# A change to a kernel

A Trainium2 kernel in raw Bass. Each change is traced through the code before it is run; then its result is given, and at the end why.

## The inputs

From the reference program:

~~~python
D_MODEL = 1024
BATCH = 1
SEQ = 256
DEPTH = 2
HEAD_DIM = 64
A_HEADS = 8
B_HEADS = 4
C_HEADS = 4
A_WIDTH = A_HEADS * HEAD_DIM
B_WIDTH = B_HEADS * HEAD_DIM
C_WIDTH = C_HEADS * HEAD_DIM
MIX_WIDTH = A_WIDTH + B_WIDTH + C_WIDTH
MOBA_BLOCK = 256
MOBA_TOPK = 3
MOBA_QCHUNK = 128
RET_CHUNK = 256
MLSTM_CHUNK = 128
PAD_MULT = 256
CONV_K = 4
RMS_EPS = 1e-6
HEAD_NORM_EPS = 1e-5
ROPE_BASE = 10000.0
SPLIT_SIZES = [A_WIDTH] * 4 + [B_WIDTH] * 4 + [C_WIDTH] * 5 + [C_HEADS, C_HEADS]
N_IN = sum(SPLIT_SIZES)
DEPTH_2 = 1
GRID_W = 64
D_MIX = D_MODEL
N_Q_HEADS = 8
N_KV_HEADS = 2
GQA_GROUP = N_Q_HEADS // N_KV_HEADS
ATTN_W = N_Q_HEADS * HEAD_DIM
KV_W = N_KV_HEADS * HEAD_DIM
LRU_W = D_MIX - ATTN_W
LRU_BLOCKS = 8
LRU_BW = LRU_W // LRU_BLOCKS
LRU_C = 8.0
CONV_W = 4
CONV_PAD_L = 2
ROPE_THETA = 10000.0
ROPE_HALF = HEAD_DIM // 2
Q_BLOCK = 128
N_EXPERTS = 32
TOP_K = 4
D_FF = D_MODEL
SWIGLU_ALPHA = 1.702
SWIGLU_LIMIT = 7.0
MOE_BLOCK = 256
NORM_EPS = 1e-5
def setup_inputs(seed=0):
    out = dict(first_inputs(seed))
    for name, value in second_inputs(seed + 1).items():
        if name != "x":
            out[name + "_2"] = value
    return out
def setup_inputs(seed=0):
    import zlib
    import numpy as np
    out = dict(_drawn_inputs(seed))
    spreads = {}
    factors = {'b_gate_2': 8.0, 'b_up_2': 24.172, 'b_down_2': 8.0}
    for name, (base, spread) in spreads.items():
        noise = np.random.default_rng([zlib.crc32(name.encode()), seed]).standard_normal(out[name].shape)
        drawn = base * np.exp(spread * noise) if base else spread * noise
        out[name] = __import__('jax').numpy.asarray(drawn.astype(out[name].dtype))
    for name, factor in factors.items():
        out[name] = (out[name] * factor).astype(out[name].dtype)
    return out
~~~

## The kernel

This version passes the check below. Parts that the changes do not touch are left out, as marked.

~~~python
from contextlib import ExitStack
import numpy as np
import concourse.bass as bass
from concourse import mybir
F32 = mybir.dt.float32
BF16 = mybir.dt.bfloat16
I32 = mybir.dt.int32
U32 = mybir.dt.uint32
ALU = mybir.AluOpType
ACT = mybir.ActivationFunctionType
AX = mybir.AxisListType.X
P = 128
D = 1024
S = 256
TC = S // P
KC = D // P
HD = 64
DEPTH = 2
A_HEADS, B_HEADS, C_HEADS = 8, 4, 4
# ... lines 20 to 24 left out
E = 32
# ... lines 26 to 29 left out
CAUSAL = 3 * P
LRU_C, SWIGLU_ALPHA, SWIGLU_LIMIT = 8.0, 1.702, 7.0
RMS_EPS, HEAD_EPS, NORM_EPS = 1e-6, 1e-5, 1e-5
SCALE = HD ** -0.5
# ... lines 34 to 37 left out
BLOCK2_TURNS = 6
EXPERT_LOADS = [("w_gate_2", 0), ("w_up_2", 0), ("w_gate_2", 1), ("w_up_2", 1), ("w_down_2", 0), ("w_down_2", 1)]
# ... lines 40 to 47 stand in the diff
COL2 = {k: DEPTH * N_ROWS1 + v for k, v in
        {"norm1": 0, "conv_w": 8, "conv_b": 24, "ba": 28, "bi": 36, "lam": 44, "attn_g": 52, "lru_g": 56, "norm2": 60}.items()}
N_ROWS = DEPTH * N_ROWS1 + 68
# ... lines 51 to 95 left out
def build(nc, ins, out):
    consts_at = ins["consts_at"]
    ctx = ExitStack()
    with ctx:
        def sb(name, shape, dt=F32):
# ... lines 101 to 104 left out
        const = sb("const", [P, ins["consts"].shape[1]])
# ... lines 106 to 110 left out
        xn = sb("xn", [P, TC, D])
        hT = sb("hT", [P, KC, S])
        yT = hT
        rows = sb("rows", [P, P])
        cols_all = sb("cols_all", [P, P])
        cols = sb("cols", [P, 32])
        gb_all = sb("gb_all", [C_HEADS, DEPTH, 2])
        gb = sb("gb", [C_HEADS, 2])
        hw_all = sb("hw_all", [P, DEPTH, 2, 256])
        hw = sb("hw", [P, 2, 256])
        roww = sb("roww", [P, D])
        qkw = sb("qkw", [P, 2, HD])
        brout = sb("brout", [P, E])
        small = sb("small", [P, 256])
        wr = sb("wr", [P, KC, E])
        mem1 = sb("mem1", [P, 8 * S])
        mem2 = sb("mem2", [P, 4 * 260])
        mem3 = sb("mem3", [P, 8 * S])
# ... lines 129 to 131 left out
        vC = sb("vC", [P, TC, C_HEADS, HD + 1])
        cg = sb("cg", [P, TC, 264])
        vgB = sb("vgB", [P, TC, 512])
        agT = sb("agT", [P, 4, S])
        eg = sb("eg", [P, 4, S])
# ... lines 137 to 141 left out
        qkC = mem3[:, 4 * S:].rearrange("p (c s) -> p c s", c=4)
# ... lines 143 to 146 left out
        rw = mem5[0:C_HEADS, :].rearrange("p (r n) -> p r n", r=9)
# ... lines 148 to 150 left out
        eC = xn_flat[:, 1024:2048].rearrange("p (c n) -> p c n", c=TC)
# ... lines 152 to 171 left out
        def lam(i):
# ... lines 173 to 183 left out
        negL, rsum, rest = piece(TC), piece(TC), piece(TC)
# ... lines 185 to 195 left out
        bank = [ctx.enter_context(nc.psum_tensor(f"bank{i}", [P, 512], F32)) for i in range(8)]
        PJ, TR, SC = bank[0:4], bank[4:6], bank[6:8]
        LB = [bank[6], bank[7], bank[4], bank[5]]
        GB, UB, YB, XS, XTB, HTB, OB = bank[0], bank[1], bank[2], bank[3], bank[4], bank[5], bank[6:8]
        x_in, consts_in = sem("x_in"), sem("consts_in")
        ident_in = sem("ident_in")
        params_in, roww_in = sem("params_in"), sem("roww_in")
# ... lines 203 to 205 left out
        x_ready = sem("x_ready")
        xn_ready = sem("xn_ready")
        xw_ready = sem("xw_ready")
        tr_ready, tr_used = sem("tr_ready"), sem("tr_used")
        pj_ready, pj_used = sem("pj_ready"), sem("pj_used")
        sc_ready, sc_used = sem("sc_ready"), sem("sc_used")
        out_ready = sem("out_ready")
# ... lines 213 to 218 left out
        fills = sem("fills")
        dve_step = sem("dve_step")
# ... lines 221 to 229 left out
        class Steps:
            def __init__(self, eng, s, base=0):
                self.eng, self.s, self.base, self.n = eng, s, base, 0
            def go(self, i):
                i.then_inc(self.s, 1)
                self.n += 1
            def wait(self):
                self.eng.wait_ge(self.s, self.base + self.n)
# ... lines 238 to 249 stand in the diff
            def load_cols(slot, w, c0, n):
                load(slot, ring[:, slot, 0:KC * n].rearrange("p (k n) -> p k n", n=n),
                     w[:, c0:c0 + n].rearrange("(k p) n -> p k n", p=P))
            def slot_free(turn, l):
# ... lines 254 to 260 stand in the diff
            with sp.Fori(0, DEPTH) as l:
                w_in = ins["w_in"][bass.ds(l, 1)].rearrange("a k n -> (a k) n")
                w_out = ins["w_out"][bass.ds(l, 1)].rearrange("a k n -> (a k) n")
                for turn in range(LAYER_TURNS - 1):
                    slot_free(turn, l)
# ... lines 266 to 275 left out
            def load_expert(e, free):
                for turn, (name, h) in enumerate(EXPERT_LOADS):
                    free(turn)
                    src = ins[name][0, e, 512 * h:512 * h + 512, :]
                    load(turn, ring[:, turn, :], src.rearrange("a (p c) n -> p (a c n)", p=P))
            def free_of_block2(turn):
# ... lines 282 to 295 stand in the diff
        def _(pool):
            def load(dst, src, s):
                pool.dma_start(dst, src).then_inc(s, 16)
            load(wr[:, :, :], ins["w_router_2"][0].rearrange("(k p) n -> p k n", p=P), wr_in)
            load(roww[:, :], ins["final_norm_w"].partition_broadcast(P), roww_in)
            pool.memset(vC[:, :, :, HD:HD + 1], 1.0).then_inc(fills, 1)
            minus_half = small[:, 224:256]
            pool.memset(minus_half, -0.5).then_inc(fills, 1)
# ... lines 304 to 316 stand in the diff
                pow_count[0] += 1
                power(n, pow_count[0])
# ... lines 319 to 329 stand in the diff
            load(bias[0:E, 1, :], ins["b_up_2"][0], bias_in)
            load(bdown[:, :], ins["b_down_2"][0], bdown_in)
            power2(2)
            pool.wait_ge(xn_ready, DEPTH + 2)
            load(roww[:, :], ins["final_g_2"].partition_broadcast(P), roww_in)
            power2(2)
# ... lines 336 to 368 stand in the diff
                def unit(u):
                    act.wait_ge(pj_ready, l * PJ_L + (PJ_0 + u + 1))
                    return PJ[u % 4]
                def used(i):
                    i.then_inc(pj_used, 1)
                def arg(n):
                    act.wait_ge(act_arg, l * ARG_L + n)
                def result(i):
                    i.then_inc(act_res, 1)
                def softmax_exp(pair):
                    arg(5 + pair)
                    for h in (2 * pair, 2 * pair + 1):
                        for j, (a, b) in enumerate(((0, P), (P, CAUSAL))):
                            n = 2 * (h % 4) + j
# ... lines 383 to 389 stand in the diff
                    used(A(eC[:, c, 256:512], b[:, 0:256], ACT.Tanh, scale=0.5))
                for c in range(2):
                    b = unit(2 + c)
# ... lines 393 to 428 stand in the diff
                softmax_exp(2)
                for c in range(TC):
                    b = unit(16 + c)
                    A(vgB[:, c, :], b[:, :], ACT.Copy)
                    used(A(eB[:, c, :], b[:, 256:512], ACT.Tanh, scale=0.5))
# ... lines 434 to 438 left out
            def unit2(u):
                act.wait_ge(pj_ready, DEPTH * PJ_L + PJ_0 + u + 1)
                return PJ[u % 4]
            def used2(i):
                i.then_inc(pj_used, 1)
            act.wait_ge(lru_w_zero, 1)
            for g, name in enumerate(("lru_wa_2", "lru_wi_2")):
                for d in range(2):
# ... lines 447 to 454 stand in the diff
            A(lam(3), lam(2), ACT.Ln).then_inc(act_res, 1)
            for c in range(2):
                b = unit2(c)
                used2(A(lraw[:, 2 * c:2 * c + 2, 2:2 + S], b[:, :].rearrange("p (c s) -> p c s", c=2), ACT.Copy))
# ... lines 459 to 471 left out
            for d in range(2):
                arg2()
                A(decay2[d][:, :, :], gate[d][0][:, :, :], ACT.Exp)
                A(gate[d][0][:, :, :], gate[d][0][:, :, :], ACT.Tanh).then_inc(act_res, 1)
# ... lines 476 to 479 left out
            for d in range(2):
                arg2()
                A(gate[d][0][:, :, :], gate[d][0][:, :, :], ACT.Sqrt, scale=-1.0).then_inc(act_res, 1)
# ... lines 483 to 485 left out
            for pair in range(4):
                arg2()
                for j in range(2):
                    for c in range(TC):
                        n = 2 * j + c
                        i = A(p2[:, 2 * (pair % 2) + j, S * c:S * (c + 1)], SC[j][:, S * c:S * (c + 1)], ACT.Exp,
                              scale=SCALE, bias=neg2[:, 4 * (pair % 2) + n:4 * (pair % 2) + n + 1],
                              accum_out=sum2[:, 4 * (pair % 2) + n:4 * (pair % 2) + n + 1])
                i.then_inc(act_res, 1)
# ... lines 495 to 501 stand in the diff
            i.then_inc(act_res, 1)
            act.sem_inc(ex["y_out"], 1)
# ... lines 504 to 506 left out
            A(as_chunks(xs_sb), by_chunk(XS[:, :]), ACT.Copy).then_inc(ex["xs_out"], 1)
            act.wait_ge(count_ready, 2)
            with act.Fori(0, E) as e:
                first = act.value_load(n_before[0:1, bass.ds(e, 1)], min_val=0, max_val=16)
                more = act.value_load(n_more[0:1, bass.ds(e, 1)], min_val=0, max_val=3)
                with act.If(more > 0):
                    with act.Fori(0, more) as b:
# ... lines 514 to 517 left out
                        A(as_chunks(xs_sb), by_chunk(XS[:, :]), ACT.Copy).then_inc(ex["act"], 1)
                        dve_at(3)
                        A(tanh_g, g_sb, ACT.Tanh, scale=SWIGLU_ALPHA / 2).then_inc(ex["act"], 1)
                        pe_at(4)
                        A(hT_sb, HTB[:, :], ACT.Copy).then_inc(ex["act"], 1)
                        pe_at(5)
                        A(yx_sb, YB[:, :], ACT.Copy).then_inc(ex["act"], 1)
                act.wait_ge(ex["gc"], e + 1)
                A(tanh_g, g_sb, ACT.Tanh, scale=SWIGLU_ALPHA / 2).then_inc(ex["eg"], 1)
                act.wait_ge(ex["xs"], e + 2)
                A(as_chunks(xs_sb), by_chunk(XS[:, :]), ACT.Copy).then_inc(ex["xs_out"], 1)
                act.wait_ge(ex["ht"], e + 1)
                A(hT_sb, HTB[:, :], ACT.Copy).then_inc(ex["ht_out"], 1)
# ... lines 531 to 537 stand in the diff
            tp = nc.tensor.transpose
# ... lines 539 to 556 left out
            pe.sem_inc(pj_ready, PJ_0)
            pe.sem_inc(out_ready, OUT_0)
            pe.wait_ge(params_in, 16 * N_PARAM_LOADS)
            pe.wait_ge(ident_in, 16)
            tp(TR[1][:, 0:N_ROWS], rows[0:N_ROWS, :], ident[0:N_ROWS, 0:N_ROWS]).then_inc(tr_ready, 1)
            with pe.Fori(0, DEPTH) as l:
                def pj(u):
                    if u >= 4:
                        pe.wait_ge(pj_used, l * PJ_L + (u - 3))
# ... lines 566 to 598 left out
                def a_out(pair):
                    b = sc([14, 17, 24, 25][pair])
                    pe.wait_ge(tr_used, l * TR_L + [9, 11, 13, 16][pair])
                    for kc in range(2):
                        for j in range(2):
                            h = 2 * pair + j
                            src = probT[:, j, 0:S] if kc == 0 else probT[:, j, S:CAUSAL]
# ... lines 606 to 619 left out
                pe.wait_ge(pj_used, l * PJ_L + 2)
# ... lines 621 to 629 left out
                pe.wait_ge(consts_in, 16)
# ... lines 631 to 645 left out
                for h in range(C_HEADS):
                    causal_scores(sc(2 + h), qkC[:, 2 + h // 2, :], qkC[:, h // 2, :], HD * (h % 2)).then_inc(sc_ready, 1)
                pe.wait_ge(pj_used, l * PJ_L + 8)
                a_scores(0)
                group(5, "tok")
                pe.wait_ge(pj_used, l * PJ_L + 10)
                pe.wait_ge(sc_used, l * SC_L + 6)
                for c in range(TC):
                    b = sc(8 + c)
                    for h in range(C_HEADS):
                        o = b[:, (HD + 1) * h:(HD + 1) * (h + 1)]
                        lhs = [wC[:, h, 0:P]] if c == 0 else [wC[:, h, P:S], wC[:, h, S:CAUSAL]]
# ... lines 658 to 692 left out
                for c in range(TC):
                    for h in range(B_HEADS):
                        o = b[:, 256 * c + HD * h:256 * c + HD * (h + 1)]
                        lhs = [sB[:, h, 0:P]] if c == 0 else [sB[:, h, P:S], sB[:, h, S:CAUSAL]]
                        for s, w in enumerate(lhs):
                            i = mm(o, w, vgB[:, s, HD * h:HD * (h + 1)], start=(s == 0), stop=(s == len(lhs) - 1),
                                   skip_group_check=True)
                i.then_inc(sc_ready, 1)
                pe.wait_ge(pj_used, l * PJ_L + 18)
# ... lines 702 to 712 stand in the diff
                pe.wait_ge(sc_used, l * SC_L + 26)
                for k in range(4):
                    out_rows(k, agT[:, k, :])
                pe.wait_ge(yB_ready, l + 1)
                b = tr(15)
                for k in range(2):
                    for c in range(TC):
# ... lines 720 to 727 stand in the diff
                tr_n[0] += 1
                return TR[tr_n[0] % 2]
            def pj2(u):
                if u >= 4:
                    pe.wait_ge(pj_used, DEPTH * PJ_L + u - 3)
                return PJ[u % 4]
            def turn_tokens(s, ready, src):
                pe.wait_ge(s, ready)
                for u in range(4):
                    b = tr2()
                    for k in (2 * u, 2 * u + 1):
                        for c in range(TC):
                            o = S * (k - 2 * u) + P * c
                            i = tp(b[:, o:o + P], src[:, c, P * k:P * (k + 1)], ident)
                    i.then_inc(tr_ready, 1)
                pe.wait_ge(tr_used, tr_n[0])
# ... lines 744 to 801 left out
            def attn_rows(ks, first):
                pe.wait_ge(y2_ready, 1 if first else 2)
# ... lines 804 to 820 left out
            pe.wait_ge(pj_used, DEPTH * PJ_L + 16)
# ... lines 822 to 825 left out
            attn_rows((1, 3), False).then_inc(out_ready, 1)
# ... lines 827 to 835 left out
            for n, (c, h) in enumerate(((0, 0), (0, 1), (1, 0), (1, 1))):
                if n == 2:
                    pe.wait_ge(tr_used, tr_n[0])
# ... lines 839 to 845 stand in the diff
                    i = mm(PJ[0][:, E * c:E * (c + 1)], hT[:, k, P * c:P * (c + 1)], wr[:, k, :],
                           start=(k == 0), stop=(k == KC - 1), skip_group_check=True)
            i.then_inc(out_ready, 1)
# ... lines 849 to 854 left out
            mm(PJ[1][:, 2 * E:3 * E], ones, mask[:, 1, :], start=False, stop=True, skip_group_check=True).then_inc(out_ready, 1)
# ... lines 856 to 868 left out
            i.then_inc(out_ready, 1)
# ... lines 870 to 908 left out
            with pe.Fori(0, E) as e:
                first = pe.value_load(n_before[0:1, bass.ds(e, 1)], min_val=0, max_val=16)
# ... lines 911 to 945 left out
                for turn in range(4):
                    weights(turn)
                    product((GB, UB)[turn % 2], turn, chunked(xT), turn // 2, False).then_inc(w_used, 1)
# ... lines 949 to 972 left out
        def _(v):
# ... lines 974 to 986 stand in the diff
                    v.wait_ge(act_res, l * RES_L + n)
# ... lines 988 to 997 left out
                def gated(out, tanh, z):
                    return stt(out=out, in0=tanh, scalar=1.0, in1=z, op0=ALU.add, op1=ALU.mult)
                def head_norm(w, gate, nth, ready):
# ... lines 1001 to 1007 left out
                    ts(small[:, 0:8], s, 1.0 / HD, HEAD_EPS, ALU.mult, ALU.add).then_inc(pow_arg, 1)
                    st.do(tt(flat, flat, w.unsqueeze(1).to_broadcast([P, TC, 256]), ALU.mult))
                    st.do(tt(flat, flat, gate, ALU.mult))
                    v.wait_ge(pow_res, l * POW_L + nth)
                    stt(out=yBC, in0=yBC, scalar=0.5, in1=bc(small[:, 32:40], HD), op0=ALU.mult,
                        op1=ALU.mult).then_inc(ready, 1)
# ... lines 1014 to 1018 left out
                ts(small[:, 0:2], small[:, 64:66], 1.0 / D, RMS_EPS, ALU.mult, ALU.add).then_inc(pow_arg, 1)
                v.wait_ge(pow_res, l * POW_L + 1)
                st.go(ts(xn[:, 0, :], x[:, 0, :], small[:, 32:33], None, ALU.mult))
                ts(xn[:, 1, :], x[:, 1, :], small[:, 33:34], None, ALU.mult).then_inc(xn_ready, 1)
# ... lines 1023 to 1035 left out
                v.wait_ge(pj_used, l * PJ_L + 4)
# ... lines 1037 to 1066 left out
                gated(qkC[:, :, :], eg[:, :, :], qkC[:, :, :]).then_inc(qkC_ready, 1)
# ... lines 1068 to 1071 left out
                for pair in range(2):
                    b = sc(pair)
                    for j in range(2):
# ... lines 1075 to 1077 left out
                               ALU.subtract, ALU.max)
                        if j:
# ... lines 1080 to 1092 stand in the diff
                                op0=ALU.mult, op1=ALU.mult))
                def a_softmax(pair):
                    neg = small[:, 96 + 4 * (pair % 2):100 + 4 * (pair % 2)]
                    for j in range(2):
                        h = 2 * pair + j
                        b = sc([6, 10, 12, 15][pair] + j)
                        sc_done(stt(out=prob[:, h % 4, :], in0=K("dist"), scalar=-(2.0 ** (-8.0 * (h + 1) / A_HEADS)),
                                    in1=b[:, 0:CAUSAL], op0=ALU.mult, op1=ALU.add))
                        v.wait_ge(sc_used, l * SC_L + ([6, 10, 12, 15][pair] + j + 1))
                        st.go(v.tensor_reduce(neg[:, 2 * j:2 * j + 1], prob[:, h % 4, 0:P], AX, ALU.max))
                        st.go(v.tensor_reduce(neg[:, 2 * j + 1:2 * j + 2], prob[:, h % 4, P:CAUSAL], AX, ALU.max))
                    st.wait()
                    arg(ts(neg, neg, -1.0, None, ALU.mult))
# ... lines 1106 to 1135 left out
                st.do(v.reciprocal(rden, rden))
                for c in range(TC):
# ... lines 1138 to 1146 stand in the diff
                v.wait_ge(pj_used, l * PJ_L + 14)
                st.do(gated(agT[:, :, :], eg[:, :, :], agT[:, :, :]))
# ... lines 1149 to 1152 left out
                v.wait_ge(pj_used, l * PJ_L + 16)
# ... lines 1154 to 1179 left out
                v.wait_ge(pj_used, l * PJ_L + 18)
                st.go(gated(vgB[:, :, 256:512], eB[:, :, :], vgB[:, :, 256:512]))
                b = sc(26)
                sc_done(v.tensor_copy(yBC, b[:, :].rearrange("p (g d) -> p g d", d=HD)))
                v.wait_ge(sc_used, l * SC_L + 27)
# ... lines 1185 to 1201 stand in the diff
                i.then_inc(act_arg, 1)
            def result2():
# ... lines 1204 to 1217 left out
            def turned_tokens(scale):
                for u in range(4):
# ... lines 1220 to 1222 left out
                    else:
                        st.go(ts(hT[:, 2 * u, :], b[:, 0:S], scale(2 * u), None, ALU.mult))
                        tr2_done(ts(hT[:, 2 * u + 1, :], b[:, S:512], scale(2 * u + 1), None, ALU.mult))
            col = lambda key, i, n=1: cols_all[:, COL2[key] + i:COL2[key] + i + n]
# ... lines 1227 to 1233 stand in the diff
            st.go(ts(lam(0), col("lam", 0, 8), -1.0, None, ALU.mult))
            result2()
            st.do(ts(small[:, 0:2], small[:, 64:66], 1.0 / D, RMS_EPS, ALU.mult, ALU.add))
            st.do(v.reciprocal(small[:, 2:4], small[:, 0:2]))
            result2()
            st.do(tt(small[:, 2:4], small[:, 2:4], small[:, 66:68], ALU.mult))
            powered(ts(small[:, 2:4], small[:, 2:4], 1.0 / D, NORM_EPS, ALU.mult, ALU.add))
            st.do(tt(small[:, 68:70], small[:, 32:34], small[:, 34:36], ALU.mult))
            for c in range(TC):
                i = ts(xn[:, c, :], xn[:, c, :], small[:, 68 + c:69 + c], None, ALU.mult)
                i.then_inc(xn_ready, 1) if c else st.go(i)
# ... lines 1245 to 1251 stand in the diff
            result2()
            arg2(ts(lam(2), lam(1), 1.0, None, ALU.add))
            v.wait_ge(act_arg, DEPTH * ARG_L + 2)
            st.do(ts(lam(4), lam(2), -1.0, None, ALU.add))
# ... lines 1256 to 1265 left out
            v.wait_ge(pj_used, DEPTH * PJ_L + 2)
# ... lines 1267 to 1277 left out
            for d in range(2):
                v.wait_ge(pj_used, DEPTH * PJ_L + 8 + 4 * d)
# ... lines 1280 to 1299 left out
            def weighted(src, key, chunks, first, ready):
                for n, c in enumerate(chunks):
                    i = ts(yT[:, first + c, :], src[:, c, :], col(key, c), None, ALU.mult)
                    i.then_inc(ready, 1) if n == len(chunks) - 1 else st.go(i)
            v.wait_ge(pj_used, DEPTH * PJ_L + 14)
# ... lines 1305 to 1371 left out
            v.wait_ge(pj_used, DEPTH * PJ_L + 16)
# ... lines 1373 to 1388 left out
            v.sem_inc(tr_used, 1)
            weighted(ao, "attn_g", (1, 3), 0, y2_ready)
            b = tr2()
# ... lines 1392 to 1414 stand in the diff
            st.wait()
# ... lines 1416 to 1441 left out
            st.do(v.tensor_reduce(rsum, gates, AX, ALU.add))
            st.do(v.reciprocal(rsum, rsum))
# ... lines 1444 to 1450 stand in the diff
            st.do(ts(place[:, :, 0:E], place[:, :, 0:E], -1.0, None, ALU.add))
            st.do(ts(nblk, PJ[1][:, 2 * E:3 * E], float(T), None, ALU.is_gt))
            for b in range(2, S // T):
                st.do(stt(out=nblk, in0=PJ[1][:, 2 * E:3 * E], scalar=float(T * b), in1=nblk, op0=ALU.is_gt, op1=ALU.add))
            st.do(v.tensor_tensor_scan(ncum, ones[:, 0:E], nblk, 0.0, ALU.mult, ALU.add))
            v.tensor_copy(n_more[:, :], nblk).then_inc(count_ready, 1)
            tt(n_before[:, :], ncum, nblk, ALU.subtract).then_inc(count_ready, 1)
# ... lines 1458 to 1464 stand in the diff
            iota = K("iota64")
            def select(at0, at1, ready):
                st2.go(ts(sel[:, 0, :], iota[:, 0:T], at0, None, ALU.is_equal))
                ts(sel[:, 1, :], iota[:, 0:T], at1, None, ALU.is_equal).then_inc(ready, 1)
# ... lines 1469 to 1472 left out
            def hidden(ready, gc_ready, tanh_ready):
# ... lines 1474 to 1478 left out
                stt(out=h_sb.rearrange("q (c p) -> q p c", c=4), in0=u_sb.rearrange("q (p c) -> q p c", c=4), scalar=1.0,
                    in1=g_sb.rearrange("q (p c) -> q p c", c=4), op0=ALU.add, op1=ALU.mult).then_inc(ready, 1)
            def add_sums(c, ready):
                for n in range(2):
                    i = tt(x[:, c, 512 * n:512 * (n + 1)], x[:, c, 512 * n:512 * (n + 1)], OB[n][:, :], ALU.add)
                    i.then_inc(ready, 1) if n else st2.go(i)
# ... lines 1485 to 1488 left out
            v.sem_inc(ex["gt_out"], 1)
# ... lines 1490 to 1494 left out
            with v.Fori(0, E) as e:
                first = v.value_load(n_before[0:1, bass.ds(e, 1)], min_val=0, max_val=16)
# ... lines 1497 to 1523 left out
                v.wait_ge(ex_step, (first + more) * EX_STEPS + (e * PRE_STEPS + PRE_STEPS))
# ... lines 1525 to 1530 left out
                hidden(ex["h"], lambda i: i.then_inc(ex["gc"], 1), lambda: (v.wait_ge(ex["eg"], e + 1), st2.wait()))
# ... lines 1532 to 1541 left out
            st = Steps(v, dve_step, st_main + E * MAIN_STEPS)
            st2 = st
            v.wait_ge(ex["o"], 2 * E + 1)
            add_sums(0, ex["acc"])
# ... lines 1546 to 1559 stand in the diff
        'w_gate_2', 'b_gate_2', 'w_up_2', 'b_up_2', 'w_down_2', 'b_down_2', 'final_g_2']
# ... lines 1561 to 1575 left out
~~~

## The check

Each version is built for the chip and then run in the instruction-level simulator with its race detector on. The run must end, and the outputs must be finite and agree with the reference within bounds. A version can fail by a data race, a semaphore race, a deadlock, NaN or inf, wrong values, a read of memory that it has not written, or a refusal by the build. The simulator fills memory that was never written with NaN and refuses most reads of bytes that still belong to an earlier tile.

## Change 1, to the kernel above

~~~diff
--- before.py
+++ after.py
@@ -40,8 +40,9 @@
 EXPERT_TURNS = len(EXPERT_LOADS)
 TR_L, PJ_L, SC_L = 16, 18, 27
 ARG_L, RES_L, POW_L = 8, 11, 3
-PJ_0, OUT_0 = 5, 1
-STEPS_L = 106
+OUT_L = 4
+PJ_0, OUT_0 = 5, 2
+STEPS_L = 105
 MAIN_STEPS, PRE_STEPS, EX_STEPS = 6, 1, 8
 N_ROWS1 = 28
 COL1 = {"norm": 0, "conv_w": 8, "conv_b": 24}
@@ -238,12 +239,34 @@
             def do(self, i):
                 self.go(i)
                 self.wait()
+        param_loads = []
+        def param(dst, src):
+            param_loads.append((dst, src))
+        for l in range(DEPTH):
+            r = N_ROWS1 * l
+            param(rows[r:r + 8, :], ins["norm_w"][l].rearrange("(c p) -> c p", p=P))
+            param(rows[r + 8:r + 24, :], ins["conv_w"][l].rearrange("t (c p) -> (t c) p", p=P))
+            param(rows[r + 24:r + 28, :], ins["conv_b"][l].rearrange("(c p) -> c p", p=P))
+        for name, key, pat in (("norm1_g_2", "norm1", "(c p) -> c p"), ("conv_w_2", "conv_w", "t (c p) -> (t c) p"),
+                               ("conv_b_2", "conv_b", "(c p) -> c p"), ("lru_ba_2", "ba", "d (c p) -> (d c) p"),
+                               ("lru_bi_2", "bi", "d (c p) -> (d c) p"), ("lru_lam_2", "lam", "d (c p) -> (d c) p"),
+                               ("attn_out_g_2", "attn_g", "(c p) -> c p"), ("lru_out_g_2", "lru_g", "(c p) -> c p"),
+                               ("norm2_g_2", "norm2", "(c p) -> c p")):
+            src = ins[name][0].rearrange(pat, p=P)
+            param(rows[COL2[key]:COL2[key] + src.shape[0], :], src)
+        param(hw_all[:, :, 0, :], ins["ret_norm_w"].partition_broadcast(P))
+        param(hw_all[:, :, 1, :], ins["mlstm_norm_w"].partition_broadcast(P))
+        param(qkw[:, 0, :], ins["q_norm_g_2"][0].partition_broadcast(P))
+        param(qkw[:, 1, :], ins["k_norm_g_2"][0].partition_broadcast(P))
+        param(brout[:, :], ins["b_router_2"][0].partition_broadcast(P))
         block = ctx.enter_context(nc.Block())
         in_loads = [len([t for t in range(LAYER_TURNS - 1) if t % SLOTS == s]) for s in range(SLOTS)]
         @block.sync
         def _(sp):
             sp.dma_start(const[:, 0:2 * P], ins["consts"][:, 0:2 * P]).then_inc(ident_in, 16)
             sp.dma_start(x[:, :, :], ins["x"][0].rearrange("(c p) d -> p c d", p=P)).then_inc(x_in, 16)
+            for dst, src in param_loads[0::2]:
+                sp.dma_start(dst, src).then_inc(params_in, 16)
             sp.wait_ge(params_in, 16 * N_PARAM_LOADS)
             def load(slot, dst, src):
                 sp.dma_start(dst, src).then_inc(w_in_slot[slot], 16)
@@ -254,7 +277,7 @@
                 if turn >= SLOTS:
                     sp.wait_ge(pj_ready, l * PJ_L + (PJ_0 + 2 * (turn - SLOTS + 1)))
                 elif turn in (3, 4):
-                    sp.wait_ge(out_ready, l + OUT_0)
+                    sp.wait_ge(out_ready, l * OUT_L + (OUT_0 - 4 + turn))
                 else:
                     sp.wait_ge(pj_ready, l * PJ_L + [1, 3, 5, 0, 0, 1][turn])
                 sp.sem_inc(load_begun, 1)
@@ -282,14 +305,14 @@
                 if turn < 4:
                     sp.wait_ge(pj_ready, PJ_0 + DEPTH * PJ_L + [2, 4, 14, 16][turn])
                 else:
-                    sp.wait_ge(out_ready, OUT_0 + DEPTH + turn)
+                    sp.wait_ge(out_ready, OUT_0 + OUT_L * DEPTH + turn)
             load_expert(slice(0, 1), free_of_block2)
             with sp.Fori(0, E - 1) as e:
                 def free_of_expert(turn):
                     sp.wait_ge(w_used, e * EXPERT_TURNS + (turn + 1))
                     sp.sem_inc(load_begun, 1)
                 load_expert(bass.ds(e + 1, 1), free_of_expert)
-            sp.wait_ge(x_ready, DEPTH + 5)
+            sp.wait_ge(x_ready, 2 * DEPTH + 10)
             sp.dma_start(out[0].rearrange("(c p) d -> p c d", p=P), xn[:, :, :]).then_inc(out_done, 16)
             sp.wait_ge(out_done, 16)
         @block.gpsimd
@@ -304,13 +327,12 @@
             def power(n, count):
                 pool.wait_ge(pow_arg, count)
                 pool.tensor_tensor(small[:, 32:32 + n], small[:, 0:n], minus_half[:, 0:n], ALU.pow).then_inc(pow_res, 1)
+            pool.wait_ge(fills, 2)
+            power(8, 1)
             pool.wait_ge(w_in_slot[1], 16)
-            rest = const[:, 2 * P:]
-            load(rest, ins["consts"][:, 2 * P:], consts_in)
-            pool.wait_ge(fills, 2)
-            with pool.Fori(0, DEPTH) as l:
-                for i, n in enumerate((2, 8, 8)):
-                    power(n, l * POW_L + (i + 1))
+            load(const[:, 2 * P:], ins["consts"][:, 2 * P:], consts_in)
+            with pool.Fori(1, DEPTH * POW_L) as i:
+                power(8, i + 1)
             base_pow = DEPTH * POW_L
             pow_count = [base_pow]
             def power2(n):
@@ -319,11 +341,11 @@
             pool.wait_ge(sc_ready, DEPTH * SC_L)
             pool.memset(lru_w[:, :, :], 0.0).then_inc(lru_w_zero, 1)
             power2(4)
-            pool.wait_ge(x_ready, DEPTH + 2)
+            pool.wait_ge(x_ready, 2 * DEPTH + 4)
             load(roww[:, :], ins["norm2_g_2"][0].partition_broadcast(P), roww_in)
             power2(20)
             power2(4)
-            pool.wait_ge(x_ready, DEPTH + 3)
+            pool.wait_ge(x_ready, 2 * DEPTH + 6)
             pool.memset(bias[:, :, :], 0.0).then_inc(bias_zero, 1)
             pool.wait_ge(bias_zero, 1)
             load(bias[0:E, 0, :], ins["b_gate_2"][0], bias_in)
@@ -336,33 +358,16 @@
         @block.scalar
         def _(act):
             A = nc.scalar.activation
-            def load(dst, src, s, **kw):
-                act.dma_start(dst, src, **kw).then_inc(s, 16)
-            for l in range(DEPTH):
-                r = N_ROWS1 * l
-                load(rows[r:r + 8, :], ins["norm_w"][l].rearrange("(c p) -> c p", p=P), params_in)
-                load(rows[r + 8:r + 24, :], ins["conv_w"][l].rearrange("t (c p) -> (t c) p", p=P), params_in)
-                load(rows[r + 24:r + 28, :], ins["conv_b"][l].rearrange("(c p) -> c p", p=P), params_in)
-            for name, key, pat in (("norm1_g_2", "norm1", "(c p) -> c p"), ("conv_w_2", "conv_w", "t (c p) -> (t c) p"),
-                                   ("conv_b_2", "conv_b", "(c p) -> c p"), ("lru_ba_2", "ba", "d (c p) -> (d c) p"),
-                                   ("lru_bi_2", "bi", "d (c p) -> (d c) p"), ("lru_lam_2", "lam", "d (c p) -> (d c) p"),
-                                   ("attn_out_g_2", "attn_g", "(c p) -> c p"), ("lru_out_g_2", "lru_g", "(c p) -> c p"),
-                                   ("norm2_g_2", "norm2", "(c p) -> c p")):
-                src = ins[name][0].rearrange(pat, p=P)
-                load(rows[COL2[key]:COL2[key] + src.shape[0], :], src, params_in)
-            load(gb_all[:, :, :], ins["gate_bias"].rearrange("l (g h) -> h l g", g=2), params_in,
-                 allow_slow_non_contiguous=True)
-            load(hw_all[:, :, 0, :], ins["ret_norm_w"].partition_broadcast(P), params_in)
-            load(hw_all[:, :, 1, :], ins["mlstm_norm_w"].partition_broadcast(P), params_in)
-            load(qkw[:, 0, :], ins["q_norm_g_2"][0].partition_broadcast(P), params_in)
-            load(qkw[:, 1, :], ins["k_norm_g_2"][0].partition_broadcast(P), params_in)
-            load(brout[:, :], ins["b_router_2"][0].partition_broadcast(P), params_in)
+            for dst, src in param_loads[1::2]:
+                act.dma_start(dst, src).then_inc(params_in, 16)
+            act.dma_start(gb_all[:, :, :], ins["gate_bias"].rearrange("l (g h) -> h l g", g=2),
+                          allow_slow_non_contiguous=True).then_inc(params_in, 16)
             act.wait_ge(x_in, 16)
             act.wait_ge(fills, 2)
             hT_rows = hT[:, :, :].rearrange("p (c k) s -> p c (k s)", c=TC)
             def squares(s, ready, src, unread, at=64):
-                act.wait_ge(s, ready)
-                for c in range(TC):
+                for c in range(TC):
+                    act.wait_ge(s, ready + (c + 1))
                     i = A(unread[:, c, :], src[:, c, :], ACT.Square, accum_out=small[:, at + c:at + 1 + c])
                 i.then_inc(act_res, 1)
             with act.Fori(0, DEPTH) as l:
@@ -383,7 +388,7 @@
                             i = A(prob[:, h % 4, a:b], prob[:, h % 4, a:b], ACT.Exp, bias=small[:, 96 + n:97 + n],
                                   accum_out=small[:, 104 + n:105 + n])
                     result(i)
-                squares(x_ready, l + 1, x, xn)
+                squares(x_ready, 2 * l, x, xn)
                 for c in range(TC):
                     b = unit(c)
                     A(cg[:, c, :], b[:, 0:264], ACT.Copy)
@@ -393,36 +398,37 @@
                     used(A(rawC[:, 2 * c:2 * c + 2, 3:3 + S], b[:, :].rearrange("p (c s) -> p c s", c=2), ACT.Copy))
                 arg(1)
                 result(A(rw[:, 3, :], rw[:, 2, :], ACT.Exp))
+                arg(2)
+                result(A(rw[:, 5, :], rw[:, 4, :], ACT.Ln))
                 for c in range(2):
                     b = unit(4 + c)
                     used(A(qkA[:, 2 * c:2 * c + 2, :], b[:, :].rearrange("p (c s) -> p c s", c=2), ACT.Copy, scale=SCALE))
-                arg(2)
-                result(A(rw[:, 5, :], rw[:, 4, :], ACT.Ln))
+                    if c == 0:
+                        arg(3)
+                        result(A(eg[:, :, :], qkC[:, :, :], ACT.Tanh, scale=0.5))
+                arg(4)
+                result(A(rw[:, 1, :], rw[:, 2, :], ACT.Exp, scale=-1.0))
                 for c in range(2):
                     b = unit(6 + c)
                     used(A(qkA[:, 4 + 2 * c:6 + 2 * c, :], b[:, :].rearrange("p (c s) -> p c s", c=2), ACT.Copy))
-                arg(3)
-                result(A(eg[:, :, :], qkC[:, :, :], ACT.Tanh, scale=0.5))
-                arg(4)
-                result(A(rw[:, 1, :], rw[:, 2, :], ACT.Exp, scale=-1.0))
-                for c in range(TC):
-                    b = unit(8 + c)
-                    A(vC[:, c, :, 0:HD], b[:, 0:256].rearrange("p (h d) -> p h d", d=HD), ACT.Copy)
-                    used(A(eC[:, c, 0:256], b[:, 256:512], ACT.Tanh, scale=0.5))
                 for pair in range(2):
                     act.wait_ge(sc_used, l * SC_L + (pair + 1))
                     w = wC[:, 2 * pair:2 * pair + 2, :]
                     result(A(w, w, ACT.Exp, scale=-1.0))
                 for c in range(TC):
+                    b = unit(8 + c)
+                    A(vC[:, c, :, 0:HD], b[:, 0:256].rearrange("p (h d) -> p h d", d=HD), ACT.Copy)
+                    used(A(eC[:, c, 0:256], b[:, 256:512], ACT.Tanh, scale=0.5))
+                softmax_exp(0)
+                for c in range(TC):
                     b = unit(10 + c)
                     used(A(vA[:, c, :], b[:, :], ACT.Copy))
-                softmax_exp(0)
+                softmax_exp(1)
                 act.wait_ge(qkC_ready, l + 1)
                 for c in range(2):
                     b = unit(12 + c)[:, :].rearrange("p (c s) -> p c s", c=2)
                     A(agT[:, 2 * c:2 * c + 2, :], b, ACT.Copy)
                     used(A(eg[:, 2 * c:2 * c + 2, :], b, ACT.Tanh, scale=0.5))
-                softmax_exp(1)
                 for c in range(2):
                     b = unit(14 + c)
                     used(A(rawB[:, 2 * c:2 * c + 2, :], b[:, :].rearrange("p (c s) -> p c s", c=2), ACT.Copy))
@@ -447,8 +453,8 @@
                     for j in range(2):
                         act.dma_start(lru_w[HD * j:HD * (j + 1), 8 * d + 4 * g:8 * d + 4 * g + 4, HD * j:HD * (j + 1)],
                                       ins[name][0, d].rearrange("(c j) i o -> j i c o", j=2)[j]).then_inc(lru_w_in, 16)
-            squares(x_ready, DEPTH + 1, x, hT_rows)
-            squares(xw_ready, 1, xn, mem1[:, :].rearrange("p (c d) -> p c d", c=TC), 66)
+            squares(x_ready, 2 * DEPTH, x, mem3[:, :].rearrange("p (c d) -> p c d", c=TC))
+            squares(xw_ready, 0, xn, mem1[:, :].rearrange("p (c d) -> p c d", c=TC), 66)
             arg2()
             A(lam(1), lam(0), ACT.Exp).then_inc(act_res, 1)
             arg2()
@@ -495,7 +501,7 @@
             for dst, src in ((sqL, gate[0][0]), (sqA, ao)):
                 arg2()
                 A(dst[:, :, :], src[:, :, :], ACT.Square).then_inc(act_res, 1)
-            squares(x_ready, DEPTH + 3, x, xn)
+            squares(x_ready, 2 * DEPTH + 4, x, xn)
             arg2()
             for c in range(TC):
                 i = A(expL[:, c, :], logits[:, c, :], ACT.Exp, bias=negL[:, c:c + 1])
@@ -531,7 +537,7 @@
                 act.wait_ge(w_used, e * EXPERT_TURNS + EXPERT_TURNS)
                 act.wait_ge(ex["o"], e * 2 + 2)
                 A(y_sb, YB[:, :], ACT.Copy).then_inc(ex["y_out"], 1)
-            squares(x_ready, DEPTH + 4, x, hT_rows)
+            squares(x_ready, 2 * DEPTH + 6, x, hT_rows)
         @block.tensor
         def _(pe):
             mm = nc.tensor.matmul
@@ -702,11 +708,10 @@
                 arrived(3, l * in_loads[3] + 2)
                 arrived(4, l * in_loads[4] + 2)
                 w = [slot_cols(3, 512), slot_cols(4, 512)]
-                def out_rows(k, lhs, first=False, last=False):
+                def out_rows(k, lhs, first=False):
                     for c in range(TC):
                         for h in range(2):
-                            i = mm(PJ[2 * c + h][:, :], lhs[:, P * c:P * (c + 1)], w[h][:, k, :], start=first, stop=last)
-                    return i
+                            mm(PJ[2 * c + h][:, :], lhs[:, P * c:P * (c + 1)], w[h][:, k, :], start=first, stop=False)
                 pe.wait_ge(tr_used, l * TR_L + 14)
                 for k in (6, 7):
                     out_rows(k, yT[:, k - 4, :], first=(k == 6))
@@ -720,8 +725,12 @@
                         i = tp(b[:, S * k + P * c:S * k + P * (c + 1)], yBC[:, 4 * c + 2 * k:4 * c + 2 * k + 2, :], ident)
                 i.then_inc(tr_ready, 1)
                 pe.wait_ge(tr_used, l * TR_L + 17)
-                out_rows(4, yT[:, 0, :])
-                out_rows(5, yT[:, 1, :], last=True).then_inc(out_ready, 1)
+                for c in range(TC):
+                    for h in range(2):
+                        for k in range(2):
+                            i = mm(PJ[2 * c + h][:, :], yT[:, k, P * c:P * (c + 1)], w[h][:, 4 + k, :], start=False,
+                                   stop=(k == 1))
+                        i.then_inc(out_ready, 1)
             tr_n = [1 + DEPTH * TR_L]
             def tr2():
                 pe.wait_ge(tr_used, tr_n[0] - 1)
@@ -839,7 +848,7 @@
                 for k in range(4, 8):
                     i = mm(LB[n][:, :], yT[:, k, P * c:P * (c + 1)], w[h][:, k, :], start=(k == 4), stop=(k == 7))
                 i.then_inc(out_ready, 1)
-            turn_tokens(x_ready, DEPTH + 3, x)
+            turn_tokens(x_ready, 2 * DEPTH + 6, x)
             pe.wait_ge(wr_in, 16)
             for c in range(TC):
                 for k in range(KC):
@@ -974,13 +983,15 @@
             tt, ts, stt = v.tensor_tensor, v.tensor_scalar, v.scalar_tensor_tensor
             def bc(a, n):
                 return a.unsqueeze(2).to_broadcast([a.shape[0], a.shape[1], n])
+            v.memset(small[:, 0:32], 1.0).then_inc(dve_step, 1)
+            v.wait_ge(dve_step, 1)
             v.wait_ge(tr_ready, 1)
             v.tensor_copy(cols_all[:, 0:N_ROWS], TR[1][:, 0:N_ROWS]).then_inc(tr_used, 1)
             v.wait_ge(tr_used, 1)
             v.wait_ge(x_in, 16)
-            v.sem_inc(x_ready, 1)
+            v.sem_inc(x_ready, 2)
             with v.Fori(0, DEPTH) as l:
-                st = Steps(v, dve_step, l * STEPS_L)
+                st = Steps(v, dve_step, l * STEPS_L + 1)
                 def arg(i):
                     i.then_inc(act_arg, 1)
                 def result(n):
@@ -1080,13 +1091,13 @@
                             sc_done(i)
                         else:
                             st.go(i)
-                v.wait_ge(pj_used, l * PJ_L + 10)
-                st.go(gated(cg[:, :, 0:256], eC[:, :, 256:512], cg[:, :, 0:256]))
                 result(7)
                 blocks = wC.rearrange("p h (j n) -> p h j n", j=3)[:, :, 0:3:2, :]
                 tri = K("tri").unsqueeze(1).unsqueeze(1).to_broadcast([P, C_HEADS, 2, P])
                 v.wait_ge(consts_in, 16)
                 st.do(tt(blocks, blocks, tri, ALU.mult))
+                v.wait_ge(pj_used, l * PJ_L + 2)
+                st.go(gated(cg[:, :, 0:256], eC[:, :, 256:512], cg[:, :, 0:256]))
                 for h in range(C_HEADS):
                     b = sc(2 + h)
                     sc_done(stt(out=wC[:, h, :], in0=b[:, 0:CAUSAL], scalar=SCALE / 4, in1=wC[:, h, :],
@@ -1138,9 +1149,10 @@
                     sc_done(tt(yBC[:, 4 * c:4 * c + 4, :], o[c][:, :, 0:HD], bc(rden[:, 4 * c:4 * c + 4], HD), ALU.mult))
                 v.wait_ge(sc_used, l * SC_L + 10)
                 flat = yBC.rearrange("p (c h) d -> p c (h d)", c=TC)
+                v.wait_ge(pj_used, l * PJ_L + 10)
                 st.do(gated(flat, eC[:, :, 0:256], flat))
+                a_softmax(1)
                 head_norm(hw[:, 1, :], cg[:, :, 0:256], 2, yC_ready)
-                a_softmax(1)
                 a_normalise(1)
                 a_turned(0)
                 a_softmax(2)
@@ -1185,17 +1197,17 @@
                 head_norm(hw[:, 0, :], vgB[:, :, 256:512], 3, yB_ready)
                 b = tr(15)
                 tr_done(v.tensor_copy(yT[:, 0:2, :], b[:, :].rearrange("p (c s) -> p c s", c=2)))
-                v.wait_ge(out_ready, l + (OUT_0 + 1))
                 for c in range(TC):
                     for h in range(2):
+                        v.wait_ge(out_ready, l * OUT_L + (OUT_0 + 2 * c + h + 1))
                         i = tt(x[:, c, 512 * h:512 * (h + 1)], x[:, c, 512 * h:512 * (h + 1)], PJ[2 * c + h][:, :], ALU.add)
-                        if c and h:
+                        if h:
                             i.then_inc(x_ready, 1)
                         else:
                             st.go(i)
-                v.wait_ge(x_ready, l + 2)
+                v.wait_ge(x_ready, 2 * l + 4)
                 assert st.n == STEPS_L, f"STEPS_L = {st.n}"
-            st = Steps(v, dve_step, DEPTH * STEPS_L)
+            st = Steps(v, dve_step, DEPTH * STEPS_L + 1)
             res = Steps(v, act_res, DEPTH * RES_L)
             n_pow, n_tr = [DEPTH * POW_L], [1 + DEPTH * TR_L]
             def arg2(i):
@@ -1227,7 +1239,7 @@
             v.wait_ge(roww_in, 16)
             for c in range(TC):
                 i = tt(xn[:, c, :], x[:, c, :], roww[:, :], ALU.mult)
-                i.then_inc(xw_ready, 1) if c else st.go(i)
+                i.then_inc(xw_ready, 1)
             st.go(v.memset(lraw[:, :, 0:2], 0.0))
             st.go(v.memset(lraw[:, :, 2 + S:3 + S], 0.0))
             st.go(ts(half_b, col("ba", 0, 16), 0.5, None, ALU.mult))
@@ -1245,7 +1257,7 @@
             for c in range(TC):
                 i = stt(out=x[:, c, :], in0=x[:, c, :], scalar=small[:, 32 + c:33 + c], in1=roww[:, :], op0=ALU.mult,
                         op1=ALU.mult)
-                i.then_inc(x_ready, 1) if c else st.go(i)
+                i.then_inc(x_ready, 1)
             st.wait()
             turned_tokens(lambda k: col("norm1", k))
             arg2(tt(lam(0), lam(0), col("lam", 0, 8), ALU.min))
@@ -1392,23 +1404,23 @@
             i = ts(small[:, 0:4], b[:, 0:4], 1.0 / LRU, NORM_EPS, ALU.mult, ALU.add)
             powered(i)
             v.sem_inc(tr_used, 1)
-            v.wait_ge(out_ready, OUT_0 + DEPTH + 1)
+            v.wait_ge(out_ready, OUT_0 + OUT_L * DEPTH + 1)
             for banks, at, last in ((PJ, 32, False), (LB, 34, True)):
                 for n in range(4):
                     c, h = n // 2, n % 2
                     if last:
-                        v.wait_ge(out_ready, OUT_0 + DEPTH + 2 + n)
+                        v.wait_ge(out_ready, OUT_0 + OUT_L * DEPTH + 2 + n)
                     part = x[:, c, 512 * h:512 * (h + 1)]
                     i = stt(out=part, in0=banks[n][:, :], scalar=small[:, at + c:at + c + 1], in1=part, op0=ALU.mult,
                             op1=ALU.add)
-                    i.then_inc(x_ready, 1) if last and n == 3 else st.go(i)
+                    i.then_inc(x_ready, 1) if last and h else st.go(i)
                 st.wait()
-            v.wait_ge(x_ready, DEPTH + 3)
+            v.wait_ge(x_ready, 2 * DEPTH + 6)
             turned_tokens(None)
             res.n += 2
             result2()
             rstd(NORM_EPS)
-            v.wait_ge(out_ready, OUT_0 + DEPTH + 6)
+            v.wait_ge(out_ready, OUT_0 + OUT_L * DEPTH + 6)
             for c in range(TC):
                 st.go(stt(out=logits[:, c, :], in0=PJ[0][:, E * c:E * (c + 1)], scalar=small[:, 32 + c:33 + c],
                           in1=brout[:, :], op0=ALU.mult, op1=ALU.add))
@@ -1444,7 +1456,7 @@
             tt(gates, gates, bc(rsum, E), ALU.mult).then_inc(gates_ready, 1)
             v.wait_ge(gates_ready, 1)
             st.go(ts(half_gates, gates, 0.5, None, ALU.mult))
-            v.wait_ge(out_ready, OUT_0 + DEPTH + 7)
+            v.wait_ge(out_ready, OUT_0 + OUT_L * DEPTH + 7)
             st.go(v.memset(place[:, :, E:E + 1], -1.0))
             st.do(stt(out=place[:, :, 0:E], in0=PJ[1][:, 0:2 * E].rearrange("p (c e) -> p c e", c=2), scalar=1.0, in1=mask,
                       op0=ALU.add, op1=ALU.mult))
@@ -1458,7 +1470,7 @@
             v.sem_inc(gates_ready, 1)
             b = tr2()
             tr2_done(v.tensor_copy(gatesT, b[0:E, 0:S]))
-            v.wait_ge(out_ready, OUT_0 + DEPTH + 8)
+            v.wait_ge(out_ready, OUT_0 + OUT_L * DEPTH + 8)
             for c in range(TC):
                 for h in range(2):
                     st.go(tt(x[:, c, 512 * h:512 * (h + 1)], x[:, c, 512 * h:512 * (h + 1)], PJ[2 * c + h][:, :], ALU.add))
@@ -1546,14 +1558,14 @@
             v.wait_ge(ex["o"], 2 * E + 2)
             add_sums(1, ex["acc"])
             v.wait_ge(ex["acc"], 2 * E + 2)
-            v.sem_inc(x_ready, 1)
+            v.sem_inc(x_ready, 2)
             result2()
             rstd(NORM_EPS)
             v.wait_ge(roww_in, 48)
             for c in range(TC):
                 i = stt(out=xn[:, c, :], in0=x[:, c, :], scalar=small[:, 32 + c:33 + c], in1=roww[:, :], op0=ALU.mult,
                         op1=ALU.mult)
-                i.then_inc(x_ready, 1) if c else st.go(i)
+                i.then_inc(x_ready, 1)
 _INS = ['x', 'norm_w', 'w_in', 'conv_w', 'conv_b', 'gate_bias', 'ret_norm_w', 'mlstm_norm_w', 'w_out', 'final_norm_w',
         'norm1_g_2', 'w_in_2', 'q_norm_g_2', 'k_norm_g_2', 'conv_w_2', 'conv_b_2', 'lru_wa_2', 'lru_ba_2', 'lru_wi_2',
         'lru_bi_2', 'lru_lam_2', 'attn_out_g_2', 'lru_out_g_2', 'w_out_2', 'norm2_g_2', 'w_router_2', 'b_router_2',
~~~

### Trace

1. Diff in order.
   - Constants: `OUT_L = 4`, `OUT_0` 1→2, `STEPS_L` 106→105.
   - Parameter loads gathered in `param_loads` and split over the sync and scalar queues (`params_in`).
   - Sync: the `slot_free` wait, the block-2 `out_ready` wait and the last `x_ready` wait.
   - Pool: every layer power is 8 wide, one power runs before the `const` load, `x_ready` targets change.
   - Scalar: `squares` waits per chunk, units and results are reordered, scratch `hT_rows`→`mem3` at block 2.
   - PE: the last out rows run bank by bank with four increments; `turn_tokens` target.
   - Vector: memset of `small[:, 0:32]`, step base +1, the `cg` gating and `a_softmax(1)` move, residual per bank, `x_ready` per chunk, `out_ready` targets.

2. Do the parameter loads still total `N_PARAM_LOADS`? Listed: 2×3 + 9 + 5 = 20, ten per queue, plus `gb_all` on scalar: 21. The removed code had 6 + 9 + 1 + 5 = 21. Destinations are disjoint, and the waits take the full 16×21, the only value at which all data has landed. The Trainium skill's DMA page says queues are not ordered against each other, and nothing here relies on such an order. Closed.

3. `out_ready`. PE starts it at 2 and adds four per layer: layer 0 gives 3..6, layer 1 gives 7..10.
   - Residual wait `l * OUT_L + (OUT_0 + 2 * c + h + 1)`: l=0 gives 3,4,5,6; l=1 gives 7,8,9,10. Agrees.
   - Slot 3 holds `w[0]`, last read by (c=1, h=0), the third increment; slot 4 by the fourth. For l=1 the waits are 4+2−4+3 = 5 and 6, exactly those. For l=0 they are 1 and 2, met by the initial 2.
   - Block 2 uses `OUT_0 + OUT_L * DEPTH + n`, base 10. Agrees.

4. Can the residual read a bank that PE still writes? Each `PJ[2c+h]` gets k=4 and k=5 (stop at k==1) before its increment; PE then writes the next bank while the vector engine reads this one. Different banks, so the collision in the skill's PSUM page does not arise. All use `start=False` after the `first=(k == 6)` rows, so accumulation continues. Next layer's units need `xn_ready`, which follows all four reads on the vector queue. Closed.

5. `x_ready`. Start 2; layer 0 gives 3,4; layer 1 gives 5,6; the first block's final norm 7,8; the LB pass 9,10; `sem_inc` 12; output 13,14.
   - `squares` targets: 2l → 1,2 then 3,4; `2*DEPTH` → 5,6; +4 → 9,10; +6 → 11,12.
   - Pool waits 8 and 10, PE 10, sync 14, vector 2l+4 = 4 and 6, then 10. All agree. `xw_ready` 0 → 1,2 with one increment per chunk.
   - The c=0 signal rides on h=1 only. The engine is strict FIFO and the h=0 write precedes it, as the old single signal after four writes also used.

6. Does early squaring of chunk 0 overwrite live bytes? In a layer the scratch is `xn[:, 0, :]`; PE still reads `yT`, which is `hT`, and the ring. `eC` in xn was gated before. At block 2 the old scratch `hT_rows` would now overlap PE's c=1 reads; it is `mem3`, 8·S = 2048 = TC·D columns. `qkC` there was consumed by PE before the out rows. Could `lraw` or `lru_w` lie in `mem3`? Their definitions are left out. `lraw` uses 4×259 = 1036 columns, a fit for `mem2` (1040); `lru_w`'s place is not printed. No printed line puts a live block there; this remains a residual risk.

7. Step counts. The residual loses one `st.go` (3→2): 106−1 = 105. The memset increments `dve_step` to 1 and is waited; bases become `l * STEPS_L + 1` and `DEPTH * STEPS_L + 1`. The other lost `go` calls are after the loop, where `st.n` counts itself. Closed.

8. Power at width 8. First call: the vector engine memsets `small[:, 0:32]` to 1.0, waits, writes 0:2, signals; Pool reads 0:8, so columns 2:8 hold 1.0. For l=1 columns 2:8 hold head-norm sums. Writes go to 32:40; the previous reader there signalled `yB_ready`, which precedes the residual. `Fori(1, 6)` waits 2..6, with the first outside: six in all = DEPTH·POW_L. `minus_half` is covered by `fills` ≥ 2. The const load comes after power 1, which needs no const past the identity. Closed.

9. Scalar reorder: do results keep their numbers? Squares 1, Exp 2, Ln 3, Tanh 4, Exp 5, wC 6 and 7, softmax 8, 9, …: unchanged, and args 1..5 appear in the same order.

10. Can it deadlock? At `arg(3)`, `pj_used` is 5, so the `pj_used` waits let PE make units through 8; at `arg(4)` it is 6, units through 9. `arg(3)` feeds on units 2,3 through the vector convolution, after `pj_used` 4. At the wC exponentials it is 8, and PE waits for 8 only after the C scores. `softmax_exp(0)` needs `a_scores(0)`, issued before `group(5)`. `softmax_exp(1)` has `pj_used` 12, so PE can reach unit 15; `a_scores(1)` sits in left-out lines. Vector runs `a_softmax(1)` earlier than `yC_ready`, while the transposed yC product is used only at `tr_used` 14. No printed cycle.

11. Moved waits. `cg` and `eC[:, :, 256:512]` are written by units 0,1: `pj_used` 2 suffices. `eC[:, :, 0:256]` is units 8,9: the wait for 10 now stands just before `gated(flat, …)`. PE waits 10 before reading `vC`.

12. `softmax_exp(0)` no longer follows the `vA` copies; does `a_out(0)` read `vA` too soon? It waits `tr_used` 9, and the vector code calls `a_turned(0)` after `a_normalise(1)`, which needs pair 1's exponentials, issued by scalar after units 10,11. `eg` is rewritten only after `qkC_ready`, and `agT` gating waits 14. Closed.

13. `a_softmax(1)` writes `small` 100:104, head_norm reads 0:8 and 32:40; the step sequence stays consistent because both count through `st`. The sc indices 10, 11 still follow 8, 9.

14. Weighing: every printed count agrees. The riskiest new access is the scalar square of chunk 0 while PE still works on chunk 1; it is closed by the move to `mem3` and by the per-chunk waits of 5 and 6. What remains open is aliasing and PE order in left-out lines. The forecast is a pass.

Verdict before the run: it passes the check (chance of passing: 80 in 100).

### Result

The version passed the check.

## Why change 1 passed

A near version failed with a data race:

~~~text
RaceCondition: Single-core race (core 0)
WRITE(hT) without proper synchronization with prior op READ(hT) which is PE instruction #784, but this WRITE is only synchronized with PE instructions through #781.
Prior Instruction I-1310 :  PE Matmult out=[dt.float32@bank3_set:[[512, 128], [1, 512]]] in=[dt.float32@ring_set+18432:[[24576, 128], [1, 512]], dt.float32@hT_set+128:[[2048, 128], [1, 128]]] start_tensor_calc=False stop_tensor_calc=False tile_size=(128, 128) tile_position=(0, 0) 
[cut]
~~~

From that version to this one:

~~~diff
--- before.py
+++ after.py
@@ -454,5 +454,5 @@
                         act.dma_start(lru_w[HD * j:HD * (j + 1), 8 * d + 4 * g:8 * d + 4 * g + 4, HD * j:HD * (j + 1)],
                                       ins[name][0, d].rearrange("(c j) i o -> j i c o", j=2)[j]).then_inc(lru_w_in, 16)
-            squares(x_ready, 2 * DEPTH, x, hT_rows)
+            squares(x_ready, 2 * DEPTH, x, mem3[:, :].rearrange("p (c d) -> p c d", c=TC))
             squares(xw_ready, 0, xn, mem1[:, :].rearrange("p (c d) -> p c d", c=TC), 66)
             arg2()
~~~

The delicate point is `act.wait_ge(s, ready + (c + 1))`: `squares` now starts chunk 0 as soon as that chunk of `x` is ready. `x_ready` starts at 2 and is 4 before the second layer's residual. The block 2 call with `2 * DEPTH` therefore waits for 5, then 6. The 5 is given after `out_ready` reaches 8, when banks 0 and 1 are finished but PE may still be multiplying into banks 2 and 3 from `yT`, and `yT = hT`.

What keeps it right is the scratch operand `mem3[:, :].rearrange("p (c d) -> p c d", c=TC)`. In the near version it was `hT_rows`, whose chunk 0 covers `hT` blocks 0 to 3, among them `yT[:, 0, :]` and `yT[:, 1, :]`.

The message fits this. The read is a Matmult into bank3 from `hT_set+128`, which is c=1, h=1, k=0, PE #784. The write is ordered only through #781. Two matmuls per bank make #781 the last one of bank 1, the one behind `x_ready` 5. The writing instruction is cut from the message; it is likely the first Square of this call. The rule, that a write must be ordered after an earlier read of the same bytes, comes from the message.

On a chip. No chip run of this version is shown, and a pass in the simulator leaves that open.

The trace in hindsight. One detail is false, without effect on the forecast. Step 13 says that `head_norm` reads `small` 0:8, but the printed `ts(small[:, 0:8], s, 1.0 / HD, HEAD_EPS, ALU.mult, ALU.add)` writes those columns, and it is Pool's `power` that reads them; they are still disjoint from 100:104. Step 6 decided it: it said that `hT_rows` "would now overlap PE's c=1 reads", which is the near version's race, and that the scratch is now `mem3`. Step 5's targets support it: 2 at the start, 4 after layer 0, 6 after layer 1, so the block 2 call waits for 5 and 6.

Step 6 left open whether a live block stands in `mem3`, since definitions such as that of `lru_w` are not printed; the simulator pass settles that for this run only. Step 10 left `a_scores(1)` to unseen lines, and step 12 rests on `a_turned(0)` raising `tr_used`, also unseen. The pass shows no deadlock or race there in the simulator.

To carry over. When a wait is split so that a consumer starts per chunk, check the bytes its scratch output overwrites against what the other engine still reads for the later chunks, not only the data it consumes.
